# A change to a kernel

A Trainium2 kernel in raw Bass. Each change is traced through the code before it is run; then its result is given, and at the end why.

## The inputs

From the reference program:

~~~python
D_MODEL = 2048
BATCH = 1
SEQ = 256
DEPTH = 1
DEC_BATCH = 8
DEC_SEQ = 4
PAST_LEN = 1024
PAGE_SIZE = 128
HEAD_DIM = 128
N_MIX_HEADS = D_MODEL // HEAD_DIM
MEM_HEADS = 4
FOX_HEADS = (N_MIX_HEADS - MEM_HEADS) // 2
HGRN_HEADS = N_MIX_HEADS - MEM_HEADS - FOX_HEADS
FOX_W = FOX_HEADS * HEAD_DIM
HGRN_W = HGRN_HEADS * HEAD_DIM
MEM_W = MEM_HEADS * HEAD_DIM
MIX_W = FOX_W + HGRN_W + MEM_W
IN_W = 3 * FOX_W + FOX_HEADS + 4 * HGRN_W + MEM_W
MEM_TOKENS = 256
Q_BLOCK = 128
HGRN_CHUNK = 64
N_GROUPS = 4
EXPERTS_PER_GROUP = 8
N_EXPERTS = N_GROUPS * EXPERTS_PER_GROUP
EXPERT_FF = D_MODEL // 4
TOP_K = 2
MOE_BLOCK = 128
EPS = 1e-6
FOX_FORGET_BIAS = 2.0
kernel_name = 'hymba_fox_hgrn2_hier_moe_step'
~~~

The reference program's inputs, by name, type and shape:

~~~text
x_prompt: float32 [1, 256, 2048]
x_sample: float32 [8, 4, 2048]
cache_fox_k: float32 [1, 80, 128, 6, 128]
cache_fox_v: float32 [1, 80, 128, 6, 128]
cache_fox_logf: float32 [1, 80, 128, 6]
cache_mem_k: float32 [1, 8, 256, 4, 128]
cache_mem_v: float32 [1, 8, 256, 4, 128]
state_hgrn: float32 [1, 8, 6, 128, 128]
page_table: int32 [8, 8]
mem_prompt: float32 [1, 256, 2048]
g_attn_norm: float32 [1, 2048]
w_in: float32 [1, 2048, 5894]
b_fox_f: float32 [1, 6]
g_fox_q: float32 [1, 128]
g_fox_k: float32 [1, 128]
lb_logits: float32 [2, 768]
g_hgrn_out: float32 [1, 128]
g_mem_norm: float32 [1, 2048]
w_mem_kv: float32 [1, 2048, 1024]
g_mem_q: float32 [1, 128]
g_mem_k: float32 [1, 128]
w_out: float32 [1, 2048, 2048]
g_ffn_norm: float32 [1, 2048]
w_router_group: float32 [1, 2048, 4]
b_router_group: float32 [1, 4]
w_router_expert: float32 [1, 2048, 32]
b_router_expert: float32 [1, 32]
w_gate_e: float32 [1, 32, 2048, 512]
w_up_e: float32 [1, 32, 2048, 512]
w_down_e: float32 [1, 32, 512, 2048]
~~~

## The kernel

This version passes the check below. Parts that the changes do not touch are left out, as marked.

~~~python
from contextlib import ExitStack
import concourse.bass as bass
from concourse import mybir
D = 2048
P = 128
KC = D // P
SEQ = 256
NB, NL = 8, 4
NS = NB * NL
T = SEQ + NS
TILES = [(0, P), (P, P), (SEQ, NS)]
MEM = 256
HF, HG, HM = 6, 6, 4
FW, MW = HF * P, HM * P
IN_W = 7 * FW + HF + MW
FF_COL = 3 * FW
NPG, PG = 8, 128
HB = 4 * HF
POOL = 80
PAST = NPG * PG
# ... lines 21 to 29 left out
HQ, HFG, HI, HGT, FQ, FK, FV, MQ = 0, 6, 12, 18, 24, 30, 36, 42
NBLK = 46
NN = HF + HF + HM + HM + HG
# ... lines 33 to 36 left out
FRONT = 4480
# ... lines 38 to 40 left out
def build(nc, x_prompt, x_sample, cache_fox_k, cache_fox_v, cache_fox_logf, cache_mem_k, cache_mem_v,
# ... lines 42 to 48 left out
    ds = bass.ds
    x_tok_d = [x_prompt[0, 0:P, :], x_prompt[0, P:SEQ, :], x_sample.rearrange("b l d -> (b l) d")]
    mem_tok_d = [mem_prompt[0, 0:P, :], mem_prompt[0, P:MEM, :]]
    w_in_d = w_in[0].rearrange("(k p) n -> p k n", p=P)
    w_kv_d = w_mem_kv[0].rearrange("(k p) n -> p k n", p=P)
    w_out_d = w_out[0].rearrange("(k p) n -> p k n", p=P)
# ... lines 55 to 63 left out
    k_pages = cache_fox_k[0].rearrange("g t h d -> g t (h d)")
    v_pages = cache_fox_v[0].rearrange("g t h d -> g t (h d)")
    ctx = ExitStack()
    with ctx:
# ... lines 68 to 96 left out
        def view(off, *dims):
            n = 1
            for d in dims:
                n *= d
            a = arena[:, off:off + n]
            if len(dims) == 2:
                return a.rearrange("p (a b) -> p a b", b=dims[1])
            if len(dims) == 3:
                return a.rearrange("p (a b c) -> p a b c", b=dims[1], c=dims[2])
            return a
        RAW = 0
        CAT = RAW + NBLK * T
        MRAW = CAT + KC * T
        MTOK = MRAW + 8 * MEM
        TOK = MTOK + 2 * 1024
        WORK = TOK + 9 * FW
        raw = view(RAW, NBLK, T)
# ... lines 114 to 117 left out
        cat = view(CAT, KC, T)
# ... lines 119 to 135 left out
        front = sb("front", [P, FRONT])
# ... lines 137 to 149 left out
        vpar = view(TOK, 2, 2, FW)
        vsam = view(TOK + 4 * FW, FW)[0:NS]
        states = view(TOK + 5 * FW, NCH, P)
        vmask = [view(TOK + 5 * FW + NCH * P + n * 4 * P, 4, P) for n in range(2)]
        ff_strips = view(TOK + 5 * FW + NCH * P, T)
        s_in = [view(MTOK + n * NB * P, NB, P) for n in range(2)]
        ktil = in_front(P, 3, P)
        parity = sb("parity", [P, 2])
# ... lines 158 to 164 stand in the diff
        decay_b = front[0:4 * HB, 1536:1536 + 2 * (PAST // 4 + NS)].rearrange("p (t n) -> p t n", t=2)
        q_diag = front[:, 2320:2320 + FW]
        sum_row = front[:, 4240:4240 + P]
# ... lines 168 to 181 stand in the diff
        mkeysT = view(MRAW + 4 * MW, HM, MEM)
# ... lines 183 to 190 stand in the diff
        HSC = TOK + 3 * D
        UNIT5 = HSC + 3 * D
        YT = UNIT5 + UNIT
        FREE = YT + KC * T
        PICKS = YT + KC * P + UNIT
        UNIT_AT = (UNIT, 2 * UNIT, UNIT5, 0, 3 * UNIT, 4 * UNIT)
        whole = [view(o, UNIT) for o in UNIT_AT] + [front[:, 0:UNIT]]
# ... lines 198 to 261 left out
        WO_K = [k for k in range(KC) if not 6 <= k < 12]
# ... lines 263 to 267 left out
        q_fox = sb("q_fox", [P, HF * 32])
        pair_sum = sb("pair_sum", [P, 8, NL])
        q_mem = sb("q_mem", [P, HM, 32])
# ... lines 271 to 276 left out
        ptab_row = sb("ptab_row", [1, NB * NPG], i32)
# ... lines 278 to 293 left out
        PS = ctx.enter_context(nc.psum_tensor("PS", [P, 8, 512], f32))
# ... lines 295 to 307 left out
        w_in_slot = [sem(f"w_in_slot{n}") for n in range(2)]
        wff_in = sem("wff_in")
        blk_filled = sem("blk_filled")
        blk_drained = sem("blk_drained")
# ... lines 312 to 316 left out
        hn_done = sem("hn_done")
        tk_filled = sem("tk_filled")
        tk_drained = sem("tk_drained")
        lf_act = sem("lf_act")
# ... lines 321 to 333 left out
        out_done = sem("out_done")
        wo_in = [sem(f"wo_in{n}") for n in range(3)]
        x_again = sem("x_again")
        wo_filled = sem("wo_filled")
# ... lines 338 to 407 left out
        gate_done = sem("gate_done")
# ... lines 409 to 411 left out
        pa_scored = sem("pa_scored")
# ... lines 413 to 416 left out
        pa_tc = sem("pa_tc")
        pa_pv = sem("pa_pv")
        pa_out = sem("pa_out")
        ptrow_in = sem("ptrow_in")
        k_in = tok_in + [sem(f"k_in{n}") for n in range(5, NPG)]
        mk_loaded = sem("mk_loaded")
        v_loaded = sem("v_loaded")
        kt_filled = sem("kt_filled")
        kt_act = sem("kt_act")
        kt_dve = sem("kt_dve")
        q_clear = sem("q_clear")
        q_set = sem("q_set")
        d_scored = sem("d_scored")
# ... lines 430 to 441 left out
        d_pv = sem("d_pv")
# ... lines 443 to 463 left out
        def by_token_fills(dst, b0):
            return [(dst[0:n, t, h0 * P:(h0 + m) * P], n, [raw[:, b0 + h, t0:t0 + n] for h in range(h0, h0 + m)])
# ... lines 466 to 471 left out
        TOKF = memory_fills(4) + memory_fills(0) + by_token_fills(ktok, FK)[0:2] + values_fills() + by_token_fills(ktok, FK)[2:6]
        NTF = len(TOKF)
        TOKB = [6, 7] * 6 + [7] * 4
        KU = 2
# ... lines 476 to 481 stand in the diff
        ORDER = [3, 4, 5, 0, 1, 2]
        LAST = [FK + h for h in range(HF)] + [FV + h for h in range(HF)] + [MQ + h for h in range(HM)] + [HGT + h for h in range(HG)]
        NLAST = len(LAST)
        LAST0 = 8 + 4 * 6
        NFILL = LAST0 + NLAST
        STEP_AT = [(12, 14)] + [(n, k) for n in range(13, 18) for k in (4, 11)] + \
                  [(n, k) for n in range(18, 21) for k in (2, 7, 12)] + [(21, 4), (21, 11)]
        assert len(STEP_AT) == NU + 2
        block = ctx.enter_context(nc.Block())
        @block.sync
        def _(sp):
# ... lines 493 to 500 left out
            for k, landed in ((0, kv_first_in), (KC // 2, w_in_slot[0])):
                sp.dma_start(wslot[0][:, k:k + KC // 2, :], w_kv_d[:, k:k + KC // 2, 0:384]).then_inc(landed, 16)
            for n in range(3):
                sp.dma_start(NORM[2 + n][0][0:NORM[2 + n][1]], x_tok_d[n]).then_inc(tok_in[2 + n], 16)
            sp.dma_start(wslot[1], w_kv_d[:, :, 384:768]).then_inc(w_in_slot[1], 16)
            sp.dma_start(g_ffn_r[:, :].rearrange("p (q k) -> p q k", q=2), g_ffn_norm[0].rearrange("(q p k) -> p q k", q=2, p=P)).then_inc(wff_in, 16)
            sp.dma_start(b_f[:, :], b_fox_f.rearrange("a h -> h a")).then_inc(wff_in, 16)
            sp.dma_start(w_ff, w_in_d[:, :, FF_COL:FF_COL + HF]).then_inc(wff_in, 16)
            sp.wait_ge(blk_filled, 3)
            sp.dma_start(wslot[0][:, :, 0:256], w_kv_d[:, :, 768:1024]).then_inc(w_in_slot[0], 16)
            hg0 = FF_COL + HF
            with sp.Fori(0, 3) as g:
                sp.wait_ge(blk_filled, g * 6 + 6)
                sp.dma_start(wslot[1][:, :, 0:2 * P], w_in_d[:, :, ds(g * 2 * P + hg0, 2 * P)]).then_inc(w_in_slot[1], 16)
                sp.dma_start(wslot[1][:, :, 2 * P:3 * P], w_in_d[:, :, ds(g * 2 * P + (hg0 + FW), P)]).then_inc(w_in_slot[1], 16)
                sp.wait_ge(blk_filled, g * 6 + 8)
                sp.dma_start(wslot[0][:, :, 0:P], w_in_d[:, :, ds(g * 2 * P + (hg0 + FW + P), P)]).then_inc(w_in_slot[0], 16)
                sp.dma_start(wslot[0][:, :, P:3 * P], w_in_d[:, :, ds(g * 2 * P + (hg0 + 2 * FW), 2 * P)]).then_inc(w_in_slot[0], 16)
            for half in (1, 0):
                sp.wait_ge(blk_filled, 26 - 2 * half)
                for k in (0, KC // 2):
                    sp.dma_start(wslot[half][:, k:k + KC // 2, :], w_in_d[:, k:k + KC // 2, 384 * (1 - half):384 * (2 - half)]).then_inc(w_in_slot[half], 16)
            for i in range(2):
                for half in (1, 0):
                    sp.wait_ge(blk_filled, 6 * i + 32 - 3 * half)
                    col = (i + 1) * FW + 384 * (1 - half)
                    sp.dma_start(wslot[half], w_in_d[:, :, col:col + 384]).then_inc(w_in_slot[half], 16)
            mq0, gt0 = IN_W - MW, IN_W - MW - FW
            sp.wait_ge(blk_filled, 41)
            sp.dma_start(wslot[1], w_in_d[:, :, mq0:mq0 + 384]).then_inc(w_in_slot[1], 16)
            sp.wait_ge(blk_filled, 44)
            sp.dma_start(wslot[0][:, :, 0:P], w_in_d[:, :, mq0 + 384:mq0 + 512]).then_inc(w_in_slot[0], 16)
            sp.dma_start(wslot[0][:, :, P:3 * P], w_in_d[:, :, gt0:gt0 + 2 * P]).then_inc(w_in_slot[0], 16)
            sp.wait_ge(blk_filled, 47)
            sp.dma_start(wslot[1], w_in_d[:, :, gt0 + 2 * P:gt0 + 5 * P]).then_inc(w_in_slot[1], 16)
            no = 0
            sp.wait_ge(tk_drained, NTF)
            for dst_p, dst_s, src in ((fox_k_p, fox_k_s, ktok), (fox_v_p, fox_v_s, vtok)):
                sp.dma_start(dst_p[0, 0].rearrange("(a t) h d -> t a (h d)", t=P), src[:, 0:2, :]).then_inc(out_done, 16)
                sp.dma_start(dst_s[0].rearrange("b l h d -> (b l) (h d)"), src[0:NS, 2, :] if src is ktok else vnew[0:NS, :]).then_inc(out_done, 16)
                no += 2
            for dst, c in ((mem_k_p, 0), (mem_v_p, 512)):
                sp.dma_start(dst[0, 0].rearrange("(a t) h d -> t a (h d)", t=P), mtok[:, :, c:c + 512]).then_inc(out_done, 16)
                no += 1
            sp.wait_ge(lft_drained, 1)
            sp.dma_start(fox_logf_p[0, 0].rearrange("(a t) h -> t a h", t=P), lftok[:, 0:2, :]).then_inc(out_done, 16)
            sp.dma_start(fox_logf_s[0].rearrange("b l h -> (b l) h"), lftok[0:NS, 2, :]).then_inc(out_done, 16)
            no += 2
            sp.dma_start(ptab_row[:, :], page_table.rearrange("(a b) g -> a (b g)", a=1)).then_inc(ptrow_in, 16)
            sp.wait_ge(ptrow_in, 16)
            def load_key_page(b, g, first=False):
                page = sp.value_load(ptab_row[0:1, ds(b * NPG + g, 1)], min_val=0, max_val=POOL - 1)
                if not first:
                    sp.wait_ge(kt_dve, NPG * (b - 1) + g + 1)
                sp.dma_start(kpage[g], k_pages[ds(page, 1)].rearrange("g t n -> t (g n)")).then_inc(k_in[g], 16)
            def load_mem_keys(b, first=False):
                if not first:
                    sp.wait_ge(kt_filled, b * KU)
                sp.dma_start(mk_in, cache_mem_k[0][ds(b, 1)].rearrange("b (a t) h d -> t (b a) (h d)", t=P)).then_inc(mk_loaded, 16)
            sp.wait_ge(decay_set, 1 + NPG)
            for t in range(2):
                old = decay[HB * t:HB * (t + 1), 0:PAST].rearrange("p (g a k) -> p a g k", a=4, k=32)
# ... lines 563 to 597 stand in the diff
                    load_key_page(b, g)
                    if g == 3:
                        load_mem_keys(b)
                if b in (4, 6):
                    sp.wait_ge(fill_done, b - 2)
                    load_wo_hgrn(b // 2)
# ... lines 604 to 612 stand in the diff
                sp.dma_start(group_unit(g, x).rearrange("p (k n) -> p k n", n=src.shape[4]),
                             src[ds(p * XQ + x, 1), g % 2].rearrange("e p k n -> p (e k) n")).then_inc(group_in[g % 3], 16)
            def load_last_unit(x):
                sp.dma_start(group_unit(GROUPS - 1, x)[:, 0:D], w_down_q[(QUADS - 1) * XQ + x, 2]).then_inc(group_in[2], 16)
            def load_last_columns():
                for c in range(4):
                    cols = slice(c * 512, (c + 1) * 512)
                    for x in range(XQ):
                        sp.dma_start(group_unit(GROUPS - 1, x)[:, D + c * 512:D + (c + 1) * 512],
# ... lines 622 to 635 left out
                    load_last_columns()
            def load_first(g, x):
                sp.dma_start(group_unit(g, x).rearrange("p (k n) -> p k n", n=FFW), w_gate_r[x, g]).then_inc(group_in[g % 3], 16)
            load_first(0, 2)
# ... lines 640 to 649 stand in the diff
            sp.wait_ge(wo_filled, NWO)
            for x in (0, 2):
                load_first(1, x)
            sp.wait_ge(lg_filled, NWO)
# ... lines 654 to 673 left out
            def expert_loads(e, first=False):
                for c in range(2):
# ... lines 676 to 678 left out
                    for q in range(2):
                        sp.dma_start(wg_u[c][:, 8 * q:8 * q + 8, :],
                                     w_gate_r[ds(e, 1), q, :, :, cols].rearrange("e p k n -> p (e k) n")).then_inc(unit_in[2 * c], 16)
                    if not first:
                        sp.wait_ge(mu_filled, e * 4 + (2 * c - 2))
                    for q in range(2):
                        sp.dma_start(wu_u[c][:, 8 * q:8 * q + 8, :],
                                     w_up_r[ds(e, 1), q, :, :, cols].rearrange("e p k n -> p (e k) n")).then_inc(unit_in[2 * c + 1], 16)
                for c in range(2):
# ... lines 688 to 690 left out
                    sp.dma_start(wd_u[c], w_down_d[ds(e, 1), :, :, cols].rearrange("e p k n -> p (e k) n")).then_inc(unit_in[4 + c], 16)
# ... lines 692 to 705 left out
        def _(pool):
# ... lines 707 to 767 left out
            for h in range(HG):
                for c in range(2):
                    if h:
                        pool.wait_ge(ds_filled, 3 * (h - 1) + 2 + c)
                    pool.tensor_tensor(vmask[c][0:NS], vsam[:, h * P:(h + 1) * P].rearrange("p (a v) -> p a v", a=1).to_broadcast([NS, 4, P]),
                                       batch_of[:, 4 * c:4 * c + 4].rearrange("p (b a) -> p b a", a=1).to_broadcast([NS, 4, P]),
                                       ALU.mult).then_inc(sm_set, 1)
                if h:
                    states_out(h - 1)
            states_out(HG - 1)
            pool.wait_ge(stp_out, 16 * HG)
# ... lines 779 to 805 stand in the diff
                    pool.dma_start(b_rt[:, NG:NG + NE], b_router_expert).then_inc(rt_in, 16)
                    pool.dma_start(w_rt_in[:, :, 0:NG], w_rg_d).then_inc(rt_in, 16)
                    pool.dma_start(w_rt_in[:, :, NG:NG + NE], w_re_d).then_inc(rt_in, 16)
            pool.wait_ge(wo_filled, 9)
            pool.memset(h_scaled[:, 2, :], 0.0).then_inc(consts_set, 1)
        @block.scalar
        def _(act):
# ... lines 813 to 815 left out
            for n, (src, m, c) in enumerate(NORM):
# ... lines 817 to 821 left out
                act.activation(rstd[0:m, c:c + 1], ssq[0:m, c:c + 1], ACT.Sqrt, bias=eps_t[0:m, :], scale=1.0 / D).then_inc(sqrt_done, 1)
                if n == 1:
                    act.wait_ge(mem1_rcp, 1)
                    act.activation(src, src, ACT.Copy, scale=rstd[:, c:c + 1]).then_inc(scaled, 1)
            act.wait_ge(lb_diff, 1)
            act.activation(lbw[:, 2:4, :], lbw[:, 0:2, :], ACT.Exp).then_inc(lb_exp, 1)
            for j in range(8):
                act.wait_ge(blk_filled, j + 1)
                act.activation(mraw[:, j, :], PS[:, j, 0:MEM], ACT.Copy).then_inc(blk_drained, 1)
            for n, j in enumerate(ORDER):
                act.wait_ge(blk_filled, 8 + n + 1)
                act.activation(raw[:, 6 * (n // 2) + n % 2, :], PS[:, j, 0:T], ACT.Copy).then_inc(blk_drained, 1)
            def group_prep(g, hq, hf, hi):
                act.wait_ge(blk_drained, g * 6 + 14)
# ... lines 836 to 839 left out
                act.activation(gV, hi, ACT.Copy).then_inc(hg_prep, 1)
            with act.Fori(0, 2) as g:
                group_prep(g, raw[:, ds(g * 2 + HQ, 2), :], raw[:, ds(g * 2 + HFG, 2), :], raw[:, ds(g * 2 + HI, 2), :])
                for n, j in enumerate(ORDER):
                    act.wait_ge(blk_filled, g * 6 + (14 + n + 1))
                    act.activation(raw[:, ds(g * 2 + (6 * (n // 2) + n % 2 + 2), 1), :], PS[:, j:j + 1, 0:T], ACT.Copy).then_inc(blk_drained, 1)
            group_prep(2, raw[:, HQ + 4:HQ + 6, :], raw[:, HFG + 4:HFG + 6, :], raw[:, HI + 4:HI + 6, :])
            for n, j in enumerate(ORDER):
                act.wait_ge(blk_filled, 26 + n + 1)
                act.activation(raw[:, FQ + n, :], PS[:, j, 0:T], ACT.Copy).then_inc(blk_drained, 1)
            def block_out(n):
                act.wait_ge(blk_filled, LAST0 + n + 1)
                act.activation(raw[:, LAST[n], :], PS[:, n % 2, 0:T], ACT.Copy).then_inc(blk_drained, 1)
# ... lines 853 to 894 left out
            def unit_step(s):
                if s < NU:
                    act.wait_ge(pa_max, s + 1)
                    if s >= 2:
                        act.wait_ge(pa_t, s - 1)
                    act.activation(probs[:, s % 2, 0:width(s)], PS[:, 2 + s % 2, 0:width(s)], ACT.Exp, bias=nmax[:, s % 2:s % 2 + 1],
                                   accum_out=psum_p[:, s % 2:s % 2 + 1]).then_inc(pa_exp, 1)
                if s >= 2:
                    fox, h, qb = UNITS[s - 2]
                    act.wait_ge(pa_pv, s - 1)
                    act.activation(cat[:, h if fox else 12 + h, qb * P:(qb + 1) * P], PS[:, 5, 0:P], ACT.Copy).then_inc(pa_out, 1)
# ... lines 906 to 920 left out
            act.wait_ge(lf_act, 1)
            act.activation(ffw[:, :], ffw[:, :], ACT.Exp, scale=-1.0).then_inc(lf_act, 1)
            act.wait_ge(lf_act, 2)
            act.activation(ffw[:, :], ffw[:, :], ACT.Ln, bias=one_t[0:HF, :]).then_inc(lf_act, 1)
# ... lines 925 to 927 left out
            act.activation(negc[:, :], PS[0:HF, 7, 0:SEQ], ACT.Copy, scale=-1.0).then_inc(negc_set, 1)
            act.wait_ge(stp_out, 16 * HG)
            for n in range(2):
                act.wait_ge(sts_out[n], 16 * HG // 2)
# ... lines 932 to 938 left out
            act.activation(after_page[:, :], PS[0:NB * HF, 4, NS:NS + NPG], ACT.Copy).then_inc(decay_set, 1)
# ... lines 940 to 950 left out
            act.wait_ge(o_added, HG)
# ... lines 952 to 961 left out
            unit_step(3)
            tokens_out(15)
            unit_step(4)
            block_out(14)
            unit_step(5)
            unit_step(6)
            block_out(15)
            act.wait_ge(blk_drained, LAST0 + 16)
            act.wait_ge(hn_sum, 5)
            for n in SUMS[6]:
# ... lines 972 to 982 stand in the diff
                block_out(n)
            unit_step(20)
            unit_step(21)
            block_out(21)
            act.wait_ge(blk_drained, NFILL)
            act.activation(raw[:, HGT:HGT + HG, :], raw[:, HGT:HGT + HG, :], ACT.Silu).then_inc(sig_done, 1)
            def mem_keys_out(b, i):
                act.wait_ge(kt_filled, b * KU + (i + 1))
                act.activation(mkeysT[:, 2 * i:2 * i + 2, :], PS[:, i, :].rearrange("p (h t) -> p h t", h=2), ACT.Copy).then_inc(kt_act, 1)
# ... lines 992 to 997 left out
            def probs_out(b):
# ... lines 999 to 1002 left out
                act.activation(dprobT[:, 3:5, :], PS[:, 5, 0:MEM].rearrange("p (a r) -> p a r", r=P), ACT.Copy).then_inc(d_tc, 1)
            def outputs_out(b):
                act.wait_ge(d_pv, b + 1)
                if b:
                    act.wait_ge(d_ot, b)
                act.activation(dout, PS[:, 6:8, :].rearrange("p a b -> p (a b)")[:, 0:FW + P], ACT.Copy).then_inc(d_oc, 1)
            act.wait_ge(out_done, 16 * N_ROWS_OUT)
            for i in range(KU):
                mem_keys_out(0, i)
            for b in range(NB):
                act.wait_ge(d_scored, b + 1)
# ... lines 1014 to 1021 left out
            for m, (n, t) in enumerate(WO_TILES):
# ... lines 1023 to 1026 left out
                act.activation(hT_blk[m % 2][:, 0:4 * w], PS[:, 5 + m % 2, 0:4 * w], ACT.Copy).then_inc(ht_drained, 1)
# ... lines 1028 to 1032 left out
            act.activation(rstd[:, 5:8], ssq[:, 5:8], ACT.Sqrt, bias=eps_t[:, :], scale=1.0 / D).then_inc(h_rstd, 1)
# ... lines 1034 to 1066 left out
        def _(dve):
            steps = [0]
            def step(ins):
                steps[0] += 1
                ins.then_inc(dve_step, 1)
                dve.wait_ge(dve_step, steps[0])
# ... lines 1073 to 1136 left out
            with dve.Fori(0, 3) as g:
# ... lines 1138 to 1176 left out
                for j in range(NL):
                    o = gO if j == 0 else gTmp
                    ins = dve.tensor_tensor(sa(o)[:, :, :, j:NL], spacked(PS[:, 6, :], j), sa(gV)[:, :, :, 0:NL - j], ALU.mult)
# ... lines 1180 to 1212 left out
            for h in range(HG):
# ... lines 1214 to 1220 left out
                for n in range(1, NCH):
                    ins = dve.scalar_tensor_tensor(out=states[:, n, :], in0=states[:, n - 1, :], scalar=decays[:, h, n:n + 1],
# ... lines 1223 to 1239 left out
            def heads_scaled(q):
                dve.wait_ge(hn_rows, q + 1)
                for a, n in enumerate(SPREAD[q]):
                    src, w, g = NORMS[n]
                    dve.scalar_tensor_tensor(out=src, in0=src, scalar=gq[:, g:g + 1], in1=PS[:, (2 if q < 4 else 6) + a, 0:w],
                                             op0=ALU.mult, op1=ALU.mult).then_inc(hn_done, 1)
            def unit_step(s):
                if 1 <= s <= NU:
                    u = s - 1
                    dve.wait_ge(pa_t, u + 1)
                    if u >= 2:
                        dve.wait_ge(pa_pv, u - 1)
                    dve.tensor_copy(probsT[:, u % 2, 0:width(u) // P, :],
                                    PS[:, 4, 0:width(u)].rearrange("p (a q) -> p a q", q=P)).then_inc(pa_tc, 1)
                if s < NU:
                    fox, h, qb = UNITS[s]
                    dve.wait_ge(pa_scored, s + 1)
                    if s >= 2:
                        dve.wait_ge(pa_exp, s - 1)
                    if fox:
                        o = PS[:, 2 + s % 2, qb * P:(qb + 1) * P]
                        step(dve.tensor_tensor(o, o, causal[:, :], ALU.add))
                    dve.tensor_reduce(nmax[:, s % 2:s % 2 + 1], PS[:, 2 + s % 2, 0:width(s)], AX.X, ALU.max, negate=True).then_inc(pa_max, 1)
                    dve.wait_ge(pa_exp, s + 1)
                    step(dve.reciprocal(psum_p[:, s % 2:s % 2 + 1], psum_p[:, s % 2:s % 2 + 1]))
                    dve.tensor_scalar(probs[:, s % 2, 0:width(s)], probs[:, s % 2, 0:width(s)], psum_p[:, s % 2:s % 2 + 1], None,
                                      ALU.mult).then_inc(pa_prob, 1)
            reciprocals(0)
            heads_scaled(0)
            dve.wait_ge(lf_act, 3)
# ... lines 1270 to 1275 left out
            dve.tensor_tensor(lfm[:, :, :], lftok[0:NS, 2:3, :].to_broadcast([NS, NB, HF]),
                              batch_of[:, :].rearrange("p (b a) -> p b a", a=1).to_broadcast([NS, NB, HF]),
                              ALU.mult).then_inc(lfm_done, 1)
            for q in (1, 2, 3):
                heads_scaled(q)
            for s in range(8):
                unit_step(s)
            reciprocals(1)
            unit_step(8)
            heads_scaled(4)
# ... lines 1286 to 1323 stand in the diff
                if b == 0:
                    dve.wait_ge(x_again, 48 + DECAY_IN)
                dve.wait_ge(fill_done, b + 1)
                if t:
# ... lines 1328 to 1331 left out
            def page_out(b, g):
                dve.wait_ge(k_in[g], b * 16 + (32 if g < 6 else 16))
                dve.transpose(keysB[:, :, g, :], kpage[g].rearrange("p (n d) -> p n d", d=32)).then_inc(kt_dve, 1)
            def decode_max(b):
                dve.wait_ge(d_scored, b + 1)
# ... lines 1337 to 1353 left out
            def decode_sums(b):
# ... lines 1355 to 1359 left out
                step(dve.reciprocal(inv[:, 1:2], psum_p[:, 3:4]))
                dve.tensor_scalar(mix[:, 0:HF, :].rearrange("p h t -> p (h t)"), strip_sum[:, 0:HF * NL], inv[:, 0:1], None, ALU.mult)
                dve.tensor_scalar(mix[:, HF:HF + HM, :], ident[:, :].rearrange("p (j c) -> p j c", c=32)[:, :, 0:NL],
                                  inv[:, 1:2], None, ALU.mult).then_inc(d_rcp, 1)
            def heads_out(b):
                dve.wait_ge(d_ot, b + 1)
                o = slice(SEQ + b * NL, SEQ + (b + 1) * NL)
# ... lines 1367 to 1380 stand in the diff
                        page_out(b, g)
            for b in range(NB):
                decode_max(b)
                if b + 1 < NB:
# ... lines 1385 to 1403 left out
            dve.tensor_tensor(w_rt, w_rt_in, G_FFN.rearrange("p (k a) -> p k a", a=1).to_broadcast([P, KC, NG + NE]), ALU.mult).then_inc(gate_done, 1)
            dve.wait_ge(bias_filled, 1)
            dve.tensor_copy(b_all, PS[:, 2, 64:64 + NG + NE])
            for m, (n, t) in enumerate(WO_TILES):
                dve.wait_ge(wo_filled, m + 1)
                if t < 2:
                    o = h_tok[:, t, n * 512:(n + 1) * 512]
                    ins = dve.tensor_tensor(o, o, PS[:, t, :], ALU.add)
                else:
                    for j in range(4):
                        o = h_tok[0:NS, 2, n * 512 + j * P:n * 512 + (j + 1) * P]
                        ins = dve.tensor_tensor(o, o, PS[32 * j:32 * j + 32, 3, n * P:(n + 1) * P], ALU.add)
# ... lines 1416 to 1422 left out
            for t, (t0, w) in enumerate(TILES):
                ins = dve.scalar_tensor_tensor(out=logits[0:w, t, :], in0=logits_ps[t][0:w],
# ... lines 1425 to 1468 left out
            for t, (t0, w) in enumerate(TILES):
                ins = dve.tensor_tensor(slot_of[0:w, t, :], chosen[0:w, t, :], PS[0:w, 5, t * NE:(t + 1) * NE], ALU.mult)
            ins.then_inc(slots_set, 1)
            dve.wait_ge(slots_set, 1)
            def gate_values():
# ... lines 1474 to 1481 left out
                for t, (t0, w) in enumerate(TILES):
                    ins = dve.tensor_tensor(gates[0:w, t, :], c1g[0:w, t, :], rw[0:w, t, 0:NE], ALU.add)
                ins.then_inc(gates_set, 1)
                dve.wait_ge(gates_set, 1)
            def pick_pair(p):
                for t in range(3):
                    ins = dve.tensor_tensor(pick_tok[:, t, :, :], iota1.rearrange("p (a s) -> p a s", a=1).to_broadcast([P, XQ, SLOTS]),
# ... lines 1489 to 1497 left out
            def pair_dve(p, first=False, last=False):
# ... lines 1499 to 1501 left out
                for t in range(3):
                    ins = dve.tensor_tensor(pick_gate[:, t, :, :], pick_tok[:, t, :, :],
# ... lines 1504 to 1564 left out
        def _(pe):
# ... lines 1566 to 1755 left out
            def unit_step(s):
                if s < NU:
                    fox, h, qb = UNITS[s]
                    if s == 0:
                        pe.wait_ge(decay_set, 1 + NPG)
                    if s == 2 * HF:
                        pe.wait_ge(hn_done, NA + HM)
                    if s >= 2:
                        pe.wait_ge(pa_exp, s - 1)
                    o = PS[:, 2 + s % 2, 0:width(s)]
                    q = raw[:, (FQ if fox else MQ) + h, qb * P:(qb + 1) * P]
                    k = raw[:, FK + h, 0:width(s)] if fox else mraw[:, h, :]
                    last = pe.matmul(o, q, k, start=True, stop=not fox)
                    if fox:
                        last = pe.matmul(o, ident[0:HF, h:h + 1].to_broadcast([HF, P]), negc[:, 0:width(s)], start=False, stop=True)
                    last.then_inc(pa_scored, 1)
                if 1 <= s <= NU:
                    u = s - 1
                    pe.wait_ge(pa_prob, u + 1)
                    if u:
                        pe.wait_ge(pa_tc, u)
                    for a in range(width(u) // P):
                        last = pe.transpose(PS[:, 4, a * P:(a + 1) * P], probs[:, u % 2, a * P:(a + 1) * P], ident[:, :])
                    last.then_inc(pa_t, 1)
                if s >= 2:
                    u = s - 2
                    fox, h, qb = UNITS[u]
                    pe.wait_ge(pa_tc, u + 1)
                    if u == 0:
                        pe.wait_ge(tk_drained, 12)
                    else:
                        pe.wait_ge(pa_out, u)
                    na = width(u) // P
                    for a in range(na):
                        v = vtok[:, a, h * P:(h + 1) * P] if fox else mtok[:, a, MW + h * P:MW + (h + 1) * P]
                        last = pe.matmul(PS[:, 5, 0:P], v, probsT[:, u % 2, a, :], start=(a == 0), stop=(a == na - 1))
                    last.then_inc(pa_pv, 1)
# ... lines 1793 to 1848 left out
            def last_block(n):
# ... lines 1850 to 1856 left out
                pe.wait_ge(blk_drained, LAST0 + max(n - 1, 0))
                slot = 1 - n // 3 % 2
                if n % 3 == 0:
                    loads = (160, 176, 176, 192, 192, 224, 208, 240)[n // 3]
                    pe.wait_ge(w_in_slot[slot], loads)
# ... lines 1862 to 1872 stand in the diff
                    h = 2 * i + a // 2
                    last = pe.transpose(PS[:, i, a * P:(a + 1) * P], mk_in[:, a % 2, h * P:(h + 1) * P], ident[:, :])
                last.then_inc(kt_filled, 1)
# ... lines 1876 to 1882 stand in the diff
                    pe.wait_ge(d_tc, b * 2)
                    pe.wait_ge(d_rcp, b)
                t, n = divmod(b, 4)
                for s in range(3):
# ... lines 1887 to 1892 stand in the diff
                            pe.matmul(PS[strip(s), 4, 0:256], q_diag[:, 32 * m - 16 * e:32 * m - 16 * e + 32],
                                      keysB[:, m, :, :].rearrange("p g k -> p (g k)"), start=False, stop=False)
# ... lines 1895 to 1905 stand in the diff
            def max_row(b):
                pe.wait_ge(d_max, 3 * b + 2)
                pe.transpose(PS[0:1, 5, 256:384], part_max[:, :], ident[:, :]).then_inc(d_row, 1)
            def max_spread(b):
# ... lines 1910 to 1912 left out
            def probs_in(b):
                pe.wait_ge(d_exp, b + 1)
                pe.matmul(PS[:, 4, 385:386], sum_row, psum_p[:, 2:3], start=True, stop=True)
# ... lines 1916 to 1921 left out
            def decode_values(b):
# ... lines 1923 to 1939 left out
                last.then_inc(d_pv, 1)
            def decode_heads(b):
# ... lines 1942 to 1945 left out
                pe.matmul(PS[:, 7, 384 + NL * HF:384 + NL * (HF + HM)], dout[:, FW:FW + P],
                          mix[:, HF:HF + HM, :].rearrange("p h t -> p (h t)"), start=True, stop=True).then_inc(d_ot, 1)
            def hgrn_prompt(b, k):
# ... lines 1949 to 1953 left out
                last = pe.matmul(PS[:, 2, :], cat[:, 6 + k, t * P:(t + 1) * P], wo_hgrn[n % 2][:, k, :], start=(k == 0), stop=(k == HG - 1))
                if k == HG - 1:
                    last.then_inc(fill_done, 1)
            def hgrn_sample(b, k):
                n = b // 2
                for j in range(4):
                    pe.matmul(PS[strip(j), 3, n * P:(n + 1) * P], cat[:, 6 + k, SEQ:T], wo_hgrn[n % 2][:, k, j * P:(j + 1) * P],
                              start=(k == 0), stop=(k == HG - 1))
            WO_IN = [(wo_in[2], 32), (wo_in[0], 64), (wo_in[1], 64), (wo_in[2], 64)]
            def rest_prompt(n, t, ks):
                for k in ks:
                    if t == 0 and k == 0:
# ... lines 1966 to 1972 stand in the diff
            def rest_sample(n):
                pe.wait_ge(*WO_IN[n])
                if n:
# ... lines 1976 to 1982 stand in the diff
                n, t = WO_TILES[m]
                w = TILES[t][1]
                pe.wait_ge(h_added, m + 1)
                if m >= 2:
# ... lines 1987 to 1990 left out
            def tile_logits(m):
                n, t = WO_TILES[m]
                w = TILES[t][1]
                pe.wait_ge(ht_drained, m + 1)
                if m == 0:
                    pe.wait_ge(gate_done, 3)
                for c in range(4):
# ... lines 1998 to 2006 stand in the diff
                more = b + 1 < NB
                hgrn_prompt(b, 0)
                max_row(b)
                hgrn_prompt(b, 1)
# ... lines 2011 to 2206 left out
N_ROWS_OUT = 8
# ... lines 2208 to 2229 left out
~~~

## The check

Each version is built for the chip and then run in the instruction-level simulator with its race detector on. The run must end, and the outputs must be finite and agree with the reference within bounds. A version can fail by a data race, a semaphore race, a deadlock, NaN or inf, wrong values, a read of memory that it has not written, or a refusal by the build. The simulator fills memory that was never written with NaN and refuses most reads of bytes that still belong to an earlier tile. The race detector takes semaphore waits and drains, with what follows from them, as order. Queue order serves between TensorE's matmuls and transposes, except in the row-tile case below; on another engine it does not order a compute instruction's write after an earlier compute instruction's read, whatever the distance. It also counts as data races, when nothing orders them, two engines on one PSUM bank and 32-partition quadrant, reads included; two matmuls from different row tiles of one tiling mode into one bank and quadrant; and two Pool instructions in which different Q7 cores both read or both write the same 16 partitions, the cores being counted from each operand's start partition. A wait on an engine's compute instruction covers its earlier compute instructions. Most reads of SBUF or PSUM bytes last written under another tensor's name are refused, padding included.

## Change 1, to the kernel above

~~~diff
--- before.py
+++ after.py
@@ -158,7 +158,6 @@
         strip_sum = sb("strip_sum", [P, 32])
         probs = view(RAW, 2, SEQ)
         probsT = view(RAW + 2 * SEQ, 2, 2, P)
-        K_EARLY = 7
         DECAY_IN = 256
         kpage = [view(RAW + 1856 + g * FW, FW) for g in range(4)] + \
                 [front[:, 3376:3376 + FW], front[:, 0:FW], view(RAW + 11328, FW), front[:, FW:2 * FW]]
@@ -168,14 +167,18 @@
         q_rep = view(RAW + 1088, HF, 4, NS)
         w_rt_in = view(RAW + 512, KC, NG + NE)
         VRING = 12
-        vring = [view(WORK + s * FW, FW) for s in range(VRING)]
+        KEYS_AT = KC * T
+        KEYS_END = KEYS_AT + HF * PAST
+        vring = [view(WORK + o + s * FW, FW) for o in (KEYS_END, 0) for s in range(VRING // 2)]
         def vpage(b, g):
-            return vring[(NPG * b + g + 6) % VRING]
-        V_EARLY = 5
-        w_last = view(WORK + 8704, KC, P)
+            return vring[(NPG * b + g) % VRING]
+        V_EARLY = 6
+        w_last = view(TOK + D, KC, P)
         vnew = view(TOK + 8 * FW, FW)
-        qk_new = view(RAW, 16, NS)
-        keysB = view(WORK + 12 * FW, 4 * HF, NPG, 32)
+        q_new = front[:, 3088:3088 + HF * NS].rearrange("p (h t) -> p h t", t=NS)
+        k_new = view(RAW + 4928, HF, NS)
+        qm_new = view(RAW, HM, NS)
+        keysB = view(WORK + KEYS_AT, 4 * HF, NPG, 32)
         dprob = view(WORK + 12 * FW + HF * PAST, 256 + NS)
         mk_in = view(MRAW, 2, MW)
         mv_in = view(MRAW + 2 * MW, 2, MW)
@@ -183,8 +186,11 @@
         mprob = view(MRAW + 4 * MW + HM * MEM, MEM)
         dprobT = view(MTOK + 1280, 5, P)
         dout = view(RAW + MQ * T, FW + P)
-        wo_hgrn = [view(o, HG, 512) for o in (RAW + 5184, RAW + 8256)]
-        wo_rest = [view(o, HF + HM, 512) for o in (RAW + 1088, WORK + 9472, WORK, WORK + 9472)]
+        wo_hgrn = [view(o, HG, 512) for o in (RAW + 8256, RAW + 5184)]
+        wo_fox = [view(o, HF, 512) for o in (RAW + 8256, WORK + 9472, WORK, WORK + 9472)]
+        wo_mem = [view(o, HM, 512) for o in (RAW + 1856, WORK + 12544, WORK + 3072, WORK + 12544)]
+        def wo_row(n, k):
+            return wo_fox[n][:, k, :] if k < HF else wo_mem[n][:, k - HF, :]
         h_tok = view(TOK, 3, D)
         UNIT = 4096
         LATE, LATE_END = 5 * UNIT, TOK
@@ -476,6 +482,8 @@
         UNITS = [(True, h, qb) for h in range(HF) for qb in range(2)] + \
                 [(False, h, qb) for h in range(HM) for qb in range(2)]
         NU = len(UNITS)
+        NU_FOX = 2 * HF
+        PAGES0 = [0, 1, 2, 3, 7, 4, 5, 6]
         def width(u):
             fox, h, qb = UNITS[u]
             return (qb + 1) * P if fox else MEM
@@ -563,35 +571,45 @@
                 for a in range(4):
                     sp.dma_start(decay_b[HB * a:HB * (a + 1), t, 0:PAST // 4].rearrange("p (g k) -> p g k", k=32), old[:, a]).then_inc(x_again, 16)
                     sp.dma_start(decay_b[HB * a:HB * (a + 1), t, PAST // 4:], decay[HB * t:HB * (t + 1), PAST:KEYS]).then_inc(x_again, 16)
-            sp.wait_ge(blk_filled, 50)
-            sp.dma_start(w_last, w_in_d[:, :, gt0 + 5 * P:gt0 + 6 * P]).then_inc(w_in_slot[0], 16)
             def load_wo_hgrn(n):
                 sp.dma_start(wo_hgrn[n % 2], w_out_d[:, 6:12, n * 512:(n + 1) * 512]).then_inc(wo_in[n % 2], 16)
             def load_wo_rest(n, landed):
-                sp.dma_start(wo_rest[n][:, 0:HF, :], w_out_d[:, 0:HF, n * 512:(n + 1) * 512]).then_inc(landed, 16)
-                sp.dma_start(wo_rest[n][:, HF:HF + HM, :], w_out_d[:, 12:16, n * 512:(n + 1) * 512]).then_inc(landed, 16)
-            for g in range(K_EARLY):
-                if g == 4:
-                    sp.wait_ge(hn_done, NN)
-                load_key_page(0, g, True)
+                sp.dma_start(wo_fox[n], w_out_d[:, 0:HF, n * 512:(n + 1) * 512]).then_inc(landed, 16)
+                sp.dma_start(wo_mem[n], w_out_d[:, 12:16, n * 512:(n + 1) * 512]).then_inc(landed, 16)
             def load_tokens(t, n):
                 sp.dma_start(h_tok[0:n, t, :], x_tok_d[t]).then_inc(x_again, 16)
+            def load_next_key_page(n):
+                g = PAGES0[n]
+                page = sp.value_load(ptab_row[0:1, ds(NPG + g, 1)], min_val=0, max_val=POOL - 1)
+                sp.wait_ge(kt_dve, n + 1)
+                sp.dma_start(kpage[g], k_pages[ds(page, 1)].rearrange("g t n -> t (g n)")).then_inc(k_in[g], 16)
             assert no == N_ROWS_OUT
+            sp.wait_ge(blk_filled, 50)
+            for g in range(4):
+                load_key_page(0, g, True)
             sp.wait_ge(out_done, 16 * no)
+            sp.wait_ge(pa_out, NU_FOX)
+            sp.dma_start(w_last, w_in_d[:, :, gt0 + 5 * P:gt0 + 6 * P]).then_inc(w_in_slot[0], 16)
+            load_key_page(0, 7, True)
+            sp.wait_ge(lf_act, 4)
+            load_wo_hgrn(0)
             sp.wait_ge(x_again, DECAY_IN)
             load_tokens(0, P)
-            sp.wait_ge(pa_out, NU)
-            load_key_page(0, K_EARLY, True)
+            load_tokens(2, NS)
+            for n in range(3):
+                load_next_key_page(n)
+            sp.wait_ge(hn_done, NN)
+            for g in range(4, 7):
+                load_key_page(0, g, True)
+            load_next_key_page(3)
+            sp.wait_ge(pa_scored, NU)
             load_mem_keys(0, True)
+            for n in range(4, NPG):
+                load_next_key_page(n)
+            sp.wait_ge(blk_filled, NFILL)
             load_tokens(1, P)
-            load_tokens(2, NS)
+            load_mem_keys(1)
             sp.wait_ge(gate_done, 2)
-            load_wo_hgrn(0)
-            for g in range(4):
-                load_key_page(1, g)
-            load_mem_keys(1)
-            for g in range(4, NPG):
-                load_key_page(1, g)
             load_wo_hgrn(1)
             for b in range(2, NB):
                 for g in range(NPG):
@@ -604,9 +622,8 @@
             sp.wait_ge(kt_dve, NB * NPG)
             sp.wait_ge(fill_done, 6)
             load_wo_rest(0, wo_in[2])
-            sp.wait_ge(d_scored, NB)
+            sp.wait_ge(d_pv, NB)
             load_wo_rest(1, wo_in[0])
-            sp.wait_ge(d_pv, NB)
             load_wo_rest(2, wo_in[1])
             def load_unit(p, g, x):
                 src = (w_gate_r, w_up_r, w_down_r)[g // 2]
@@ -640,10 +657,10 @@
             load_first(1, 3)
             sp.wait_ge(d_ot, NB)
             sp.wait_ge(fill_done, NB)
+            load_first(0, 0)
+            sp.wait_ge(wo_filled, 3)
             load_first(0, 1)
-            sp.wait_ge(wo_filled, 3)
             sp.wait_ge(gate_done, 3)
-            load_first(0, 0)
             load_first(0, 3)
             sp.wait_ge(wo_filled, 6)
             load_wo_rest(3, wo_in[2])
@@ -779,27 +796,25 @@
             for n in range(2):
                 pool.wait_ge(sts_out[n], 16 * HG // 2)
             pool.wait_ge(ptrow_in, 16)
-            pool.wait_ge(blk_filled, 50)
             def load_values(b, g):
                 used = NPG * b + g - VRING
                 if used >= 0 and (g == 0 or used % NPG == 0):
                     pool.wait_ge(d_pv, used // NPG + 1)
                 if (b, g) == (0, V_EARLY):
                     pool.wait_ge(blk_filled, NFILL)
-                    pool.wait_ge(mk_loaded, 16)
                 page = pool.value_load(ptab_row[0:1, ds(b * NPG + g, 1)], min_val=0, max_val=POOL - 1)
                 pool.dma_start(vpage(b, g), v_pages[ds(page, 1)].rearrange("g t n -> t (g n)")).then_inc(v_in[b % 2], 16)
             def load_mem_values(b):
                 pool.dma_start(mv_in, cache_mem_v[0][ds(b, 1)].rearrange("b (a t) h d -> t (b a) (h d)", t=P)).then_inc(mv_loaded, 16)
+            pool.wait_ge(pa_scored, NU)
+            load_mem_values(0)
+            pool.wait_ge(blk_filled, NFILL - 1)
             for b in range(NB):
                 for g in range(NPG):
                     load_values(b, g)
                     if g == 3 and b:
                         pool.wait_ge(d_pv, b)
                         load_mem_values(b)
-                if b == 0:
-                    pool.wait_ge(pa_out, NU)
-                    load_mem_values(0)
                 if b == 1:
                     pool.wait_ge(gate_done, 1)
                     pool.dma_start(b_rt[:, 0:NG], b_router_group).then_inc(rt_in, 16)
@@ -972,11 +987,21 @@
                 square(n)
             unit_step(7)
             roots(1)
+            def queries_rep(c):
+                for a in range(4):
+                    act.activation(q_rep[32 * a:32 * a + 32, :, c, :], raw[32 * c:32 * c + 32, FQ:FQ + HF, SEQ:T], ACT.Copy)
             unit_step(8)
+            queries_rep(0)
             block_out(16)
             unit_step(9)
+            queries_rep(1)
             unit_step(10)
+            queries_rep(2)
             block_out(17)
+            queries_rep(3)
+            act.wait_ge(x_again, DECAY_IN)
+            act.activation(q_new, raw[:, FQ:FQ + HF, SEQ:T], ACT.Copy)
+            act.activation(k_new, raw[:, FK:FK + HF, SEQ:T], ACT.Copy).then_inc(lf_act, 1)
             for n in range(18, 21):
                 for i in range(3):
                     unit_step(3 * n - 43 + i)
@@ -1286,38 +1311,13 @@
             unit_step(9)
             heads_scaled(5)
             unit_step(10)
-            for q in (6, 7, 8):
-                unit_step(3 * q - 7)
-                heads_scaled(q)
-                unit_step(3 * q - 6)
-                unit_step(3 * q - 5)
-            unit_step(20)
-            unit_step(21)
-            dve.memset(q_fox[:, :], 0.0).then_inc(q_clear, 1)
-            dve.memset(q_mem[:, :, :], 0.0).then_inc(q_clear, 1)
-            dve.tensor_copy(sum_row.rearrange("p (a r) -> p a r", a=4),
-                            pair_sum[:, :, :].rearrange("p (a h) l -> p a (h l)", a=1).to_broadcast([P, 4, 32])).then_inc(q_clear, 1)
-            dve.wait_ge(x_again, DECAY_IN)
-            dve.memset(q_diag, 0.0).then_inc(q_clear, 1)
-            dve.wait_ge(hn_done, NN)
-            for c in range(4):
-                for a in range(4):
-                    dve.tensor_copy(q_rep[32 * a:32 * a + 32, :, c, :], raw[32 * c:32 * c + 32, FQ:FQ + HF, SEQ:T])
-            dve.wait_ge(pa_out, NU)
-            dve.memset(PS[96:P, 4, 0:256 + NS], 0.0)
-            dve.tensor_copy(qk_new[:, 0:2 * HF, :], raw[:, FQ:FQ + 2 * HF, SEQ:T])
-            dve.tensor_copy(qk_new[:, 2 * HF:2 * HF + HM, :], raw[:, MQ:MQ + HM, SEQ:T]).then_inc(gate_done, 1)
-            dve.wait_ge(out_done, 16 * N_ROWS_OUT)
-            dve.memset(dprobT[:, :, :], 0.0).then_inc(q_clear, 1)
-            dve.wait_ge(q_clear, 5)
-            dve.wait_ge(gate_done, 1)
             def queries(b):
                 q = slice(b * NL, (b + 1) * NL)
                 for a in range(4):
                     dve.tensor_copy(q_diag[32 * a:32 * a + 32].rearrange("p (n c) -> p n c", c=32)[:, :, NL * a:NL * a + NL],
                                     q_rep[32 * a:32 * a + 32, :, :, q].rearrange("p h c t -> p (h c) t"))
-                dve.tensor_copy(q_fox[:, :].rearrange("p (h c) -> p h c", c=32)[:, :, 0:NL], qk_new[:, 0:HF, q])
-                dve.tensor_copy(q_mem[:, :, 0:NL], qk_new[:, 2 * HF:2 * HF + HM, q]).then_inc(q_set, 1)
+                dve.tensor_copy(q_fox[:, :].rearrange("p (h c) -> p h c", c=32)[:, :, 0:NL], q_new[:, :, q])
+                dve.tensor_copy(q_mem[:, :, 0:NL], qm_new[:, :, q]).then_inc(q_set, 1)
             def filler_added(b):
                 n, t = divmod(b, 2)
                 o = h_tok[:, t, n * 512:(n + 1) * 512]
@@ -1367,14 +1367,45 @@
                 heads = PS[:, 7, 384:384 + (HF + HM) * NL].rearrange("p (h t) -> p h t", t=NL)
                 dve.tensor_copy(cat[:, 0:HF, o], heads[:, 0:HF, :])
                 dve.tensor_copy(cat[:, 12:16, o], heads[:, HF:HF + HM, :]).then_inc(d_out, 1)
+            dve.memset(q_fox[:, :], 0.0).then_inc(q_clear, 1)
+            dve.memset(q_mem[:, :, :], 0.0).then_inc(q_clear, 1)
+            dve.tensor_copy(sum_row.rearrange("p (a r) -> p a r", a=4),
+                            pair_sum[:, :, :].rearrange("p (a h) l -> p a (h l)", a=1).to_broadcast([P, 4, 32])).then_inc(q_clear, 1)
+            unit_step(11)
+            heads_scaled(6)
+            dve.wait_ge(x_again, DECAY_IN)
+            dve.memset(q_diag, 0.0).then_inc(q_clear, 1)
+            unit_step(12)
+            dve.wait_ge(blk_filled, 50)
+            unit_step(13)
+            page_out(0, 0)
+            unit_step(14)
+            heads_scaled(7)
+            page_out(0, 1)
+            unit_step(15)
+            page_out(0, 2)
+            unit_step(16)
+            page_out(0, 3)
+            unit_step(17)
+            heads_scaled(8)
+            page_out(0, 7)
+            unit_step(18)
+            unit_step(19)
+            page_out(0, 4)
+            page_out(0, 5)
+            unit_step(20)
+            page_out(0, 6)
+            dve.memset(PS[96:P, 4, 0:256 + NS], 0.0)
+            step(dve.tensor_copy(qm_new, raw[:, MQ:MQ + HM, SEQ:T]))
+            dve.wait_ge(lf_act, 4)
+            dve.wait_ge(q_clear, 4)
             queries(0)
-            dve.wait_ge(blk_filled, NFILL)
-            for g in range(2):
-                page_out(0, g)
+            unit_step(21)
+            dve.wait_ge(pa_out, NU)
+            dve.memset(dprobT[:, :, :], 0.0).then_inc(gate_done, 1)
+            dve.wait_ge(gate_done, 1)
             dve.wait_ge(sig_done, 1)
             dve.tensor_tensor(cat[:, 6:6 + HG, :], cat[:, 6:6 + HG, :], raw[:, HGT:HGT + HG, :], ALU.mult).then_inc(gate_done, 1)
-            for g in range(2, NPG):
-                page_out(0, g)
             def pages_out(b, pages):
                 if b < NB:
                     for g in pages:
@@ -1862,11 +1893,12 @@
                 project(n % 2, T, xT, w_last if n == NLAST - 1 else wslot[slot], n % 3 * P, between=between)
             for n in range(NLAST):
                 last_block(n)
-            pe.wait_ge(blk_drained, NFILL)
             pe.wait_ge(hn_done, NN)
             pe.wait_ge(pa_out, NU)
             def mem_keys_in(b, i):
                 pe.wait_ge(mk_loaded, b * 16 + 16)
+                if b == 0:
+                    pe.wait_ge(blk_drained, NFILL)
                 if b:
                     pe.wait_ge(kt_act, b * KU + i - 1)
                 for a in range(4):
@@ -1876,7 +1908,6 @@
             def strip(j):
                 return slice(32 * j, 32 * j + 32)
             def decode_scores(b):
-                pe.wait_ge(kt_act, (b + 1) * KU)
                 pe.wait_ge(kt_dve, (b + 1) * NPG)
                 pe.wait_ge(q_set, b + 1)
                 if b:
@@ -1887,6 +1918,8 @@
                     pe.matmul(PS[strip(s), 4, 0:256 + NS], sel_rows[:, n, 2 * s:2 * s + 2, :, :].rearrange("p h a l -> p (h a l)"),
                               decay_b[:, t, :], start=True, stop=False)
                 for e in range(2):
+                    if b == 0:
+                        mem_keys_in(0, e)
                     for c in range(4):
                         for s in range(3):
                             m = 4 * (2 * s + e) + c
@@ -1895,11 +1928,12 @@
                 for e in range(2):
                     for s in range(3):
                         h = 2 * s + e
-                        pe.matmul(PS[strip(s), 4, 256:256 + NS], q_fox[:, 32 * h - 16 * e:32 * h - 16 * e + 32], qk_new[:, HF + h, :],
+                        pe.matmul(PS[strip(s), 4, 256:256 + NS], q_fox[:, 32 * h - 16 * e:32 * h - 16 * e + 32], k_new[:, h, :],
                                   start=False, stop=False)
                 for s in range(3):
                     pe.matmul(PS[strip(s), 4, 256:256 + NS], rep16[:, :, :].rearrange("p e r -> p (e r)"), causal16[:, b, :],
                               start=False, stop=True)
+                pe.wait_ge(kt_act, (b + 1) * KU)
                 for j in range(HM):
                     last = pe.matmul(PS[strip(j), 5, 0:MEM], q_mem[:, j, :], mkeysT[:, j, :], start=True, stop=True)
                 last.then_inc(d_scored, 1)
@@ -1966,7 +2000,7 @@
                         pe.wait_ge(*WO_IN[n])
                     if n and k == 0:
                         pe.wait_ge(h_added, WO_TILES.index((n - 1, t)) + 1)
-                    last = pe.matmul(PS[:, t, :], cat[:, WO_K[k], t * P:(t + 1) * P], wo_rest[n][:, k, :],
+                    last = pe.matmul(PS[:, t, :], cat[:, WO_K[k], t * P:(t + 1) * P], wo_row(n, k),
                                      start=(k == 0), stop=(k == HF + HM - 1))
                     if k == HF + HM - 1:
                         last.then_inc(wo_filled, 1)
@@ -1976,7 +2010,7 @@
                     pe.wait_ge(h_added, WO_TILES.index((n - 1, 2)) + 1)
                 for k in range(HF + HM):
                     for j in range(4):
-                        last = pe.matmul(PS[strip(j), 3, n * P:(n + 1) * P], cat[:, WO_K[k], SEQ:T], wo_rest[n][:, k, j * P:(j + 1) * P],
+                        last = pe.matmul(PS[strip(j), 3, n * P:(n + 1) * P], cat[:, WO_K[k], SEQ:T], wo_row(n, k)[:, j * P:(j + 1) * P],
                                          start=(k == 0), stop=(k == HF + HM - 1))
                 last.then_inc(wo_filled, 1)
             def tile_transposed(m):
@@ -1998,9 +2032,6 @@
                     last = pe.matmul(logits_ps[t][0:w], hT_blk[m % 2][:, c * w:(c + 1) * w], w_rt[:, 4 * n + c, :],
                                      start=(n == 0 and c == 0), stop=(n == 3 and c == 3))
                 last.then_inc(lg_filled, 1)
-            pe.wait_ge(blk_drained, NFILL)
-            for i in range(KU):
-                mem_keys_in(0, i)
             decode_scores(0)
             pe.wait_ge(gate_done, 2)
             for b in range(NB):
~~~

### Trace

1. Hunks in the diff's order.
- K_EARLY is removed.
- vring is split round the keys, and vpage and V_EARLY=6 change. w_last goes to TOK+D. qk_new becomes q_new (front), k_new and qm_new (RAW). keysB goes to WORK+KEYS_AT.
- The wo_hgrn slots are swapped; wo_rest becomes wo_fox and wo_mem with wo_row.
- NU_FOX and PAGES0 are new.
- SP loads are reordered, on pa_out 12, lf_act 4, hn_done, pa_scored and kt_dve. The wo_rest and load_first order shifts.
- Pool starts on pa_scored NU, then blk_filled NFILL-1.
- ACT makes q_rep, q_new, k_new and a fourth lf_act.
- DVE's set-up and page_out(0, ·) are interleaved with unit steps. The memset of PSUM bank 4 moves up, and gate_done and q_clear are recounted.
- PE transposes memory keys inside decode_scores(0), and the kt_act wait moves.

2. Offsets. T=288, so CAT=13248, MRAW=17856, MTOK=19904, TOK=21952, WORK=28864. Relative to WORK, the keys take 4608..10752, V slots 0-5 take 10752..15360, V slots 6-11 take 0..4608, and dprob starts at 9216+6144=15360 as before. The ranges meet without overlap, and the arena does not grow.

3. Does keysB overwrite weights still in use? The wslot declarations are left out; the sizes suggest slot 0 is 4608..10752 and slot 1 is above it. NLAST=22, LAST0=32, NFILL=54. `slot = 1 - n // 3 % 2` gives slot 0 for n=15..17, slot 1 for 18..20, and n=21 uses w_last. `dve.wait_ge(blk_filled, 50)` covers n=17. Pool's wait on 53 covers n=20, and at g=6 NFILL covers xT. The waits fit that layout.

4. Ring reuse: (1,4) has used=0 and waits d_pv 1; (2,4) has used=8 and waits d_pv 2; (2,0) has used=4 and also waits, for d_pv 1. Each reused page belongs to a finished batch.

5. w_last covers TOK+2048..4096, which is h_tok[1]. Its load follows out_done and `sp.wait_ge(pa_out, NU_FOX)`, so fox reads of vtok are over. `load_tokens(1, P)` waits for NFILL, after block 21. Exact vtok and states offsets are left out.

6. New query buffers. q_new is front 3088..3280, between q_diag's end at 3088 and kpage[4] at 3376. k_new is RAW 4928..5120, between kpage[3]'s end and 5184. qm_new is RAW 0..128, over probs slot 0. Its last user is unit 18, and `dve.wait_ge(pa_t, u + 1)` in unit_step(20) waits for 20, so those transposes are done. q_rep on ACT reads FQ after pa_max 9, which covers DVE's heads_scaled(1..3). The ACT copies move between 32-aligned partition blocks, so the operands look legal.

7. wo_hgrn[0] at RAW 8256..11328 lies on FQ, FK and FV. SP waits on pa_out 12 and lf_act 4; the latter covers q_rep, q_new and k_new. wo_hgrn[1] at 5184..8256 waits for gate_done 2, after the HGT read. wo_fox[0] reuses slot 0 after fill_done 6; the placing of hgrn_sample is left out.

8. Deadlock? ACT's x_again 256 comes from 16 DMAs of 16, issued after decay_set and tk_drained, neither needing later ACT work. pa_out 12 comes at ACT step 13. SP then loads w_last and page 7, and reloads pages 0-2 on kt_dve 1..3, which DVE gives after units 13, 14 and 15. hn_done NN follows unit 17; pages 4-6 then land for DVE between units 19 and 20 and after 20. PE block 21 needs only w_last, which is already issued. pa_scored 20 is PE step 19, before block 21. No cycle appears.

9. Counts. PAGES0 matches the page_out order 0,1,2,3,7,4,5,6, so kt_dve n+1 frees the right page. q_clear gets 3+1=4 and the wait is 4. gate_done gets dprobT, then cat, so 2 at that point. x_again reaches 304 with the token loads. These agree.

10. Bank 4. The removed order was `dve.wait_ge(pa_out, NU)` and then `dve.memset(PS[96:P, 4, 0:256 + NS], 0.0)`. The new order is `unit_step(20)`, `page_out(0, 6)`, the same memset, and only later `dve.wait_ge(pa_out, NU)`. What touches bank 4 just before? In unit_step(20), u=19 and width 256, DVE waits for pa_t 20 and pa_pv 18. It then issues `dve.tensor_copy(probsT[:, u % 2, ...], PS[:, 4, 0:width(u)]...).then_inc(pa_tc, 1)`, reading partitions 0..127, columns 0..255. The memset writes partitions 96..127, columns 0..287. They overlap in 32 partitions by 256 columns.

11. Is that read ordered before the write? PE is no party, since pa_t 20 covers its last transpose. On DVE, `s < NU` is false for s=20, so no step() or pa_exp wait follows the copy. page_out(0, 6) waits on k_in[6] ≥ 16. SP issued that load after hn_done NN and before its own wait on pa_scored NU, so nothing in it depends on pa_tc 20. The transpose has no wait on itself. The step() around qm_new waits only after the memset. Queue order on Vector does not order a compute instruction's write after an earlier compute instruction's read in this check. Formerly pa_out 20 implied pa_pv 20, which implied PE's wait on pa_tc 20; that chain now comes too late. The pair is unordered.

12. Correction to any thought that distance saves it: the intervening page_out is a long instruction, but the check's rule says distance gives nothing. The Trainium skill's page on VectorE calls DRAIN a start-to-start gap and not a visibility fence, so it offers no order to rely on either.

13. Remaining places. The dprobT memset follows pa_out NU, and the mtok output DMA is covered through out_done, SP and k_in[7]. mem_keys_in(0, e) writes banks 0 and 1 after blk_drained NFILL. decode_scores(0) starts after q_set 1, which covers the bank 4 memset. wo_rest(1) and (2) both wait for d_pv NB. These close.

14. Weighing: slots, counts and progress hold on the printed lines. The memset of bank 4 lost the wait standing between it and DVE's last probsT copy, on every schedule. The data would probably still be right, so the forecast is a race report at that memset.

Verdict before the run: it fails with a data race (chance of passing: 10 in 100).

### Result

The version failed with a data race.

~~~text
RaceCondition: Single-core race (core 0)
WRITE(PS) without proper synchronization with prior op READ(PS) which is DVE instruction #648, but this WRITE is only synchronized with DVE instructions through #645.
Prior Instruction I-4372 : DVE TensorCopy wait:S[pa_pv]>=18 out=[dt.float32@arena_set+768:[[45888, 128], [1, 256]]] in=[dt.float32@PS_set+2048:[[4096, 128], [1, 256]]]  update:S[pa_tc]++1
Current Instruction I-4375 : DVE Memset out=[dt.float32@PS_set+395264:[[4096, 32], [1, 288]]] mode=Const constant=0 
~~~

## Trying a fix

Step 10 found this fault, and step 11 showed why it is unordered: #648 is the last `probsT` copy from bank 4, I-4375 is the moved memset, and its order reaches only #645. A repair can wait on that copy's completion: `pa_tc` at `NU`, immediately before the memset, which keeps the memset early.

~~~diff
--- before.py
+++ after.py
@@ -1396,4 +1396,5 @@
             unit_step(20)
             page_out(0, 6)
+            dve.wait_ge(pa_tc, NU)
             dve.memset(PS[96:P, 4, 0:256 + NS], 0.0)
             step(dve.tensor_copy(qm_new, raw[:, MQ:MQ + HM, SEQ:T]))
~~~

Each of the 20 units adds one to `pa_tc`, and `unit_step(20)` issues the twentieth copy before the new wait. The wait therefore covers every bank 4 read on Vector and cannot deadlock. No count or space changes. The remaining risk is a second fault that this race hid, likely in the early page loads into `front` or over TOK, whose earlier users are partly left out. Chance of passing: 80 in 100.

The patched version passed the check.

The run confirms that the wait closes the race and that no second fault shows; the patched version was not run on a chip. It cures the fault with a real order. Vector gives up only the freedom to start the memset before its last copy has completed, and the memset stays early, ahead of the wait on `pa_out`. The forecast's risk in `front` and TOK rested partly on left-out lines, and no fault appeared there.

## Why change 1 failed

The deciding rule is the check's: on an engine other than TensorE, queue order does not order a compute instruction's write after an earlier compute instruction's read, whatever the distance. Before the change, `dve.wait_ge(pa_out, NU)` stood above the memset, and PE's `pe.wait_ge(pa_tc, u + 1)` led from the last copy to it.

A chip would likely be unharmed. The Trainium skill's PSUM page calls VectorE's queue strict FIFO, and one Vector instruction, the page transpose, lies between. Its stale-data measurement on the VectorE page concerns reads after writes and vanished with one intervening instruction. No chip run is shown.

The trace in hindsight. Steps 10 and 11 decided it: the overlap with the last probsT copy and the lost chain of waits both match the message. The result bears out step 12: the intervening transpose gave no order in the check.

Step 8 is false where it says block 21 "needs only w_last". `pe.wait_ge(blk_drained, LAST0 + max(n - 1, 0))` also asks for 32 + 20 = 52 drained blocks. No deadlock follows, since the patched version passed with the same line.

Step 5 is false where it says that the offset of states is left out: `states = view(TOK + 5 * FW, NCH, P)` is printed and starts at TOK+3840, so the last 256 columns of w_last lie on it, an overlap that the step did not trace.

Step 3 rested on wslot declarations left out, step 5 on vtok, which is left out, and step 7 on the placing of hgrn_sample. The patched version's pass clears these in the simulator only.

To carry over. When a compute instruction's write on an engine other than TensorE is moved up, check that a semaphore wait or a drain before it still covers the same engine's earlier compute reads of the bytes that it writes, in SBUF as in PSUM. A wait left below the moved write, or a long instruction in between, gives no order in this check.
